# A change to a kernel

A Trainium2 kernel in Tile. Each change is traced through the code before it is run; then its result is given, and at the end why.

## The inputs

From the reference program:

~~~python
D_MODEL = 1024
BATCH = 1
SEQ = 512
DEPTH = 2
N_A_LAYERS = DEPTH // 2
N_B_LAYERS = DEPTH - N_A_LAYERS
CHUNK = 128
GMLP_WIDTH = 2 * D_MODEL
GMLP_GROUPS = 16
GMLP_GROUP_DIM = GMLP_WIDTH // GMLP_GROUPS
N_HEADS = 16
HEAD_DIM = D_MODEL // N_HEADS
Q_BLOCK = 128
FFN_HIDDEN = -(-8 * D_MODEL // (3 * 256)) * 256
EPS = 1e-6
kernel_name = "yoco_gmlp_fox_adaln_sandwich"
_drawn_inputs = setup_inputs
def setup_inputs(seed: int = 0) -> dict:
    key = jax.random.key(seed)
    ks = jax.random.split(key, 26)
    D, F, GW = D_MODEL, FFN_HIDDEN, GMLP_WIDTH
    def nrm(k, shape, scale):
        return jax.random.normal(k, shape, jnp.float32) * scale
    def gain(k, shape):
        return 1.0 + nrm(k, shape, 0.05)
    return {
        "x": nrm(ks[0], (BATCH, SEQ, D), 1.0),
        "c": nrm(ks[1], (BATCH, D), 1.0),
        "ada_w": nrm(ks[2], (DEPTH, D, 6 * D), 0.5 * D ** -0.5),
        "ada_b": nrm(ks[3], (DEPTH, 6 * D), 0.01),
        "pre_mix_g": gain(ks[4], (DEPTH, D)),
        "post_mix_g": gain(ks[5], (DEPTH, D)),
        "pre_ffn_g": gain(ks[6], (DEPTH, D)),
        "post_ffn_g": gain(ks[7], (DEPTH, D)),
        "ffn_w_gu": nrm(ks[8], (DEPTH, D, 2 * F), D ** -0.5),
        "ffn_w_down": nrm(ks[9], (DEPTH, F, D), F ** -0.5),
        "a_w_in": nrm(ks[10], (N_A_LAYERS, D, 2 * GW), D ** -0.5),
        "a_b_in": nrm(ks[11], (N_A_LAYERS, 2 * GW), 0.01),
        "a_ln_g": gain(ks[12], (N_A_LAYERS, GW)),
        "a_ln_b": nrm(ks[13], (N_A_LAYERS, GW), 0.01),
        "a_w_s": nrm(ks[14], (N_A_LAYERS, GMLP_GROUPS, CHUNK, CHUNK), 0.5 * CHUNK ** -0.5),
        "a_b_s": 1.0 + nrm(ks[15], (N_A_LAYERS, GMLP_GROUPS, CHUNK), 0.1),
        "a_w_out": nrm(ks[16], (N_A_LAYERS, GW, D), GW ** -0.5),
        "kv_ada_w": nrm(ks[17], (D, 2 * D), 0.5 * D ** -0.5),
        "kv_ada_b": nrm(ks[18], (2 * D,), 0.01),
        "kv_norm_g": gain(ks[19], (D,)),
        "kv_w": nrm(ks[20], (D, 2 * D + N_HEADS), D ** -0.5),
        "kv_b_f": jax.random.uniform(ks[21], (N_HEADS,), jnp.float32, 1.0, 5.0),
        "k_norm_g": gain(ks[22], (HEAD_DIM,)),
        "b_w_qg": nrm(ks[23], (N_B_LAYERS, D, 2 * D), D ** -0.5),
        "b_q_norm_g": gain(ks[24], (N_B_LAYERS, HEAD_DIM)),
        "b_w_o": nrm(ks[25], (N_B_LAYERS, D, D), D ** -0.5),
    }
def setup_inputs(seed=0):
    import zlib
    import numpy as np
    out = dict(_drawn_inputs(seed))
    spreads = {}
    factors = {'pre_mix_g': 2.991,
     'post_ffn_g': 2.765,
     'a_b_in': 8.0,
     'a_ln_g': 8.0,
     'a_ln_b': 55.33,
     'kv_ada_b': 8.0,
     'kv_norm_g': 4.006,
     'k_norm_g': 8.0,
     'b_q_norm_g': 6.878}
    for name, (base, spread) in spreads.items():
        noise = np.random.default_rng([zlib.crc32(name.encode()), seed]).standard_normal(out[name].shape)
        drawn = base * np.exp(spread * noise) if base else spread * noise
        out[name] = __import__('jax').numpy.asarray(drawn.astype(out[name].dtype))
    for name, factor in factors.items():
        out[name] = (out[name] * factor).astype(out[name].dtype)
    return out
~~~

## The kernel

This version passes the check below. Parts that the changes do not touch are left out, as marked.

~~~python
from collections import deque
from contextlib import ExitStack
import concourse.bass as bass
import concourse.tile as tile
from concourse import mybir
from concourse.masks import make_identity
from concourse._compat import with_exitstack
F32 = mybir.dt.float32
F32R = mybir.dt.float32r
I32 = mybir.dt.int32
BF16 = mybir.dt.bfloat16
AF = mybir.ActivationFunctionType
ALU = mybir.AluOpType
AX = mybir.AxisListType
PSUM = bass.MemoryType.PSUM
P = 128
D = 1024
S = 512
NT = S // P
KT = D // P
GW = 2048
NG = 16
FF = 2816
NF = FF // P
NH = 16
HD = 64
EPS = 1e-6
BIG = 1.0e30
RSQ_MAGIC = float(0x5F3759DF)
C_ADAB = 0
C_KVB = 96
C_PREM = 112
C_POSTM = 128
C_PREF = 144
C_POSTF = 160
C_KVG = 176
C_BS = 184
NCOL = 200
VF_W = (352, 344, 344)
VF_O = (0, 352, 696)
ORDER = (
    "f f B f f f g t1 C f t0 f f V t2 t3 s0 f s1 f f f v0 v1 H s2 s3 v2 z0 v3 f f",
    "f z1 f R L t1 t3 g f f t0 f t2 f T s0 s1 f f f f v0 s2 s3 v1 v2 v3",
)
TRANS_BANK = "aapp"
def f32(ap):
    return ap.bitcast(F32)
@with_exitstack
def tile_yoco_trunk(ctx: ExitStack, tc: tile.TileContext, x, c, cols, ada_t, kv_ada_t,
                    w_in0, w_in, b_in, ln_g, ln_b, ws_t, w_out, w_gu, w_down,
                    w_k, w_vf, w_q, w_gate, w_o, kqn, bf, out):
    nc = tc.nc
    sub, add, mul = ALU.subtract, ALU.add, ALU.mult
    TT, TS, STT = nc.vector.tensor_tensor, nc.vector.tensor_scalar, nc.vector.scalar_tensor_tensor
    ACT, MM = nc.scalar.activation, nc.tensor.matmul
    const = ctx.enter_context(tc.tile_pool(name="const", bufs=1))
    small = ctx.enter_context(tc.tile_pool(name="small", bufs=2))
    hp = ctx.enter_context(tc.tile_pool(name="hp", bufs=16))
    wp = ctx.enter_context(tc.tile_pool(name="wp", bufs=2))
    acc = ctx.enter_context(tc.tile_pool(name="acc", bufs=4, space=PSUM))
    aux = ctx.enter_context(tc.tile_pool(name="aux", bufs=2, space=PSUM))
    dram = ctx.enter_context(tc.tile_pool(name="dram", bufs=2, space=bass.MemoryType.DRAM))
    c_bc = const.tile([P, D], F32, name="c_bc")
    c_row = small.tile([1, D], F32, name="c_row", tag="t4", bufs=2)
    nc.sync.dma_start(c_row, c)
    colv = const.tile([P, NCOL], F32, name="colv")
    nc.sync.dma_start(colv, cols)
    xs = []
    def load_x(pool, **kw):
        for n in range(NT):
            xs.append(pool.tile([P, D], F32, name=f"x{n}", **kw))
            nc.sync.dma_start(xs[n], x[n * P:(n + 1) * P, :])
    ident = const.tile([P, P], F32, name="ident")
    make_identity(nc, ident)
    identr = const.tile([P, P], F32R, name="identr")
    nc.vector.tensor_copy(identr, ident)
    ones = const.tile([P, P], F32, name="ones")
    nc.vector.memset(ones, 1.0)
    ACT(c_row, c_row, AF.Silu)
    c_ps = [aux.tile([P, 512], F32, name="ps_s") for j in range(2)]
    for j in range(2):
        MM(c_ps[j], ones[0:1, :], c_row[:, j * 512:(j + 1) * 512], start=True, stop=True)
    def raw_tile():
        return wp.tile([P, 1024], F32, name="raw", tag="raw", bufs=3)
    def load_split(src, width=1024, lo_eng=nc.vector, pool=None, bufs=2, slot=1024, hi_eng=None,
                   tag=None):
        raw = raw_tile()
        nc.sync.dma_start(raw[:, :width], src)
        pool = pool or wp
        hi = pool.tile([P, slot], F32R, name="whi", tag=tag or "whi", bufs=bufs)
        if hi_eng is None:
            ACT(hi[:, :width], raw[:, :width], AF.Copy)
        else:
            hi_eng.tensor_copy(hi[:, :width], raw[:, :width])
        lo = pool.tile([P, slot], F32R, name="wlo", tag=tag or "wlo", bufs=bufs)
        lo_eng.tensor_tensor(lo[:, :width], raw[:, :width], f32(hi[:, :width]), sub)
        return hi, lo
    def cols_of(hl_, nw):
        return lambda j: tuple(t[:, j * nw:(j + 1) * nw] for t in hl_)
    def load_split_h(src):
        raw = raw_tile()
        nc.sync.dma_start(raw, src)
        parts = []
        for j in range(2):
            hi = hp.tile([P, S], F32R, name="hT")
            ACT(hi, raw[:, j * 512:(j + 1) * 512], AF.Copy)
            lo = hp.tile([P, S], F32R, name="hT")
            TT(lo, raw[:, j * 512:(j + 1) * 512], f32(hi), sub)
            parts.append((hi, lo))
        return lambda j: parts[j]
    def rsqrt(dst, s0, s1, width):
        m, t, q = (small.tile([P, 32], F32, name=f"rs_{i}", bufs=3)[:, :width] for i in range(3))
        if s1 is None:
            TS(m, s0, EPS, None, add)
        else:
            STT(m, s0, EPS, s1, add, add)
        TS(dst.bitcast(I32), m.bitcast(I32), -0.5, RSQ_MAGIC, mul, add)
        TT(t, dst, dst, mul)
        TT(t, t, m, mul)
        TS(q, t, 0.375, -1.25, mul, add)
        TT(q, q, t, mul)
        STT(dst, q, 1.875, dst, add, mul)
        TT(t, dst, dst, mul)
        STT(t, t, -0.5, m, mul, mul)
        STT(dst, t, 1.5, dst, add, mul)
    def rsqrt1(dst, s0, s1, width=1, keep=lambda ins: ins, between=lambda: None):
        m, t = (small.tile([P, 2], F32, name=f"rq_{i}", bufs=3)[:, :width] for i in range(2))
        if s1 is None:
            keep(TS(m, s0, EPS, None, add))
        else:
            STT(m, s0, EPS, s1, add, add)
        keep(ACT(t, m, AF.Sqrt))
        between()
        keep(nc.vector.reciprocal(dst, t))
        keep(TT(t, dst, dst, mul))
        keep(STT(t, t, -0.5, m, mul, mul))
        keep(STT(dst, t, 1.5, dst, add, mul))
    bg = deque()
    def run_bg(k=1):
        for _ in range(k):
            if bg:
                bg.popleft()()
    bgp = []
    def ada_block(src, dst):
        raw = bgp[-1].tile([P, 1024], F32, name="rawb", bufs=1) if bgp else raw_tile()
        nc.sync.dma_start(raw, src)
        nc.vector.tensor_tensor_reduce(raw, raw, c_bc, 1.0, 0.0, mul, add, dst)
    def ada_src(which, blk):
        kind, layer, j = which
        return kv_ada_t[j, blk] if kind == "kv" else ada_t[layer, j, blk]
    def ada_bias(which):
        kind, layer, j = which
        o = C_KVB + 8 * j if kind == "kv" else C_ADAB + 48 * layer + 8 * j
        return colv[:, o:o + 8]
    def pair_cols(name, w_scale, w_shift, c_gain):
        a = const.tile([P, KT], F32, name=f"A_{name}")
        b = const.tile([P, KT], F32, name=f"B_{name}")
        for blk in range(KT):
            bg.append(lambda blk=blk: ada_block(ada_src(w_scale, blk), a[:, blk:blk + 1]))
        for blk in range(KT):
            bg.append(lambda blk=blk: ada_block(ada_src(w_shift, blk), b[:, blk:blk + 1]))
        def fin():
            TT(a, a, ada_bias(w_scale), add)
            STT(a, a, 1.0, colv[:, c_gain:c_gain + 8], add, mul)
            TT(b, b, ada_bias(w_shift), add)
        bg.append(fin)
        return a, b
    def gate_row(name, w_gate_, c_gain, defer=False):
        g = const.tile([P, KT], F32, name=f"g_{name}")
        box = []
        for blk in range(KT):
            bg.append(lambda blk=blk: ada_block(ada_src(w_gate_, blk), g[:, blk:blk + 1]))
        def fin():
            TT(g, g, ada_bias(w_gate_), add)
            TT(g, g, colv[:, c_gain:c_gain + 8], mul)
            row = const.tile([P, D], F32, name="grow", tag="grow", bufs=1)
            box.append(row)
            d = dram.tile([1, D], F32, name="gd")
            nc.sync.dma_start(d.rearrange("o (p k) -> (o p) k", k=KT), g)
            nc.sync.dma_start(row, d.partition_broadcast(P))
        if defer:
            return box, fin
        bg.append(fin)
        return box
    edge = {}
    def behind_norm():
        es = ExitStack()
        for e in "AD":
            es.enter_context(tc.issue_after(edge[e].ins))
        return es
    def new_h():
        hh = [hp.tile([P, S], F32R, name="hT") for _ in range(2 * KT)]
        return hh[:KT], hh[KT:]
    def evac_h(h, kt, cs, src, a, b, full_eng, hi_eng, lo_eng, full=None):
        hi, lo = h[0][kt][:, cs], h[1][kt][:, cs]
        w = cs.stop - cs.start
        if full is None:
            full = small.tile([P, w], F32, name="hfull", tag="t2" if w == S else "hf", bufs=3 if w == S else 4)
        if full_eng is nc.scalar:
            edge["A"] = ACT(full, src, AF.Identity, bias=b[:, kt:kt + 1], scale=a[:, kt:kt + 1])
        else:
            edge["D"] = TS(full, src, a[:, kt:kt + 1], b[:, kt:kt + 1], mul, add)
        if hi_eng is nc.scalar:
            ACT(hi, full, AF.Copy)
        else:
            nc.vector.tensor_copy(hi, full)
        last = lo_eng.tensor_tensor(lo, full, f32(hi), sub)
        if lo_eng is nc.vector:
            edge["D"] = last
    def x_scaled(n, r):
        xr = small.tile([P, D], F32, name="xr", tag="t4", bufs=2)
        ACT(xr, xs[n], AF.Copy, scale=r[:, n:n + 1])
        return xr
    def prenorm_half(half, r, h, a, b, keep=None):
        xr = [x_scaled(2 * half + j, r) for j in range(2)]
        cs = slice(half * 256, half * 256 + 256)
        for kp in range(KT // 2):
            ps = aux.tile([P, 2, 256], F32, name="ps_x", tag="ps_s" if kp % 2 else "ps_t")
            for i in range(2):
                kt = 2 * kp + i
                for j in range(2):
                    nc.tensor.transpose(ps[:, i, j * P:(j + 1) * P], xr[j][:, kt * P:(kt + 1) * P], ident)
            for i in range(2):
                evac_h(h, 2 * kp + i, cs, ps[:, i, :], a, b, (nc.scalar, nc.vector)[kp % 2], nc.vector,
                       nc.vector if kp % 2 and i else nc.gpsimd)
            if keep is not None:
                nc.scalar.copy(keep[kp][:, :, cs], ps)
    def moving(srcs, kts, nw, lhs, evac, width=1024, tail=0, tail_load=None, groups=None,
               extra=None, n_bg=1):
        banks = {}
        npc = len(srcs)
        per = kts // npc
        def mms(i, n, piece):
            if n not in banks:
                banks[n] = acc.tile([P, 512], F32, name="acc")[:, :nw]
            for j in range(per):
                kt = i * per + j
                lh, ll = lhs(kt, n)
                wh, wl = piece(j)
                MM(banks[n], lh, wh, start=kt == 0, stop=False)
                MM(banks[n], lh, wl, start=False, stop=False)
                MM(banks[n], ll, wh, start=False, stop=kt == kts - 1)
        for i in range(npc - tail):
            piece = cols_of(load_split(srcs[i], width), nw)
            if extra:
                extra(i)
            run_bg(n_bg)
            for n in range(NT):
                mms(i, n, piece)
                if i == npc - 1:
                    evac(n, banks[n])
        if tail:
            held = []
            for i in range(npc - tail, npc):
                held.append((i, tail_load(i - (npc - tail), srcs[i])))
            for grp in groups or [[n] for n in range(NT)]:
                for i, piece in held:
                    for n in grp:
                        mms(i, n, piece)
                        if i == npc - 1:
                            evac(n, banks[n])
    def sumsq(src, dst):
        junk = small.tile([P, 512], BF16, name="junk", tag="junk", bufs=1)
        ACT(junk[:, :src.shape[-1]], src, AF.Square, scale=D ** -0.5, accum_out=dst)
    def first_half(y0, ss, row):
        def evac(n, ps):
            TT(y0[:, n, :], ps, row()[:, 0:512], mul)
            sumsq(ps, ss[:, 2 * n:2 * n + 1])
        return evac
    def residual(n, y0, ps, ss, row, sx, raw=1):
        sumsq(ps, ss[:, 2 * n + 1:2 * n + 2])
        y1 = small.tile([P, 512], F32, name="y1", bufs=1)
        r = small.tile([P, 1], F32, name="rpost")
        def gain():
            TT(y1, ps, row[:, raw * 512:raw * 512 + 512], mul)
# ... lines 276 to 285 left out
    def xrs(n, sx, r):
        rsqrt1(r[:, n:n + 1], sx[:, 2 * n:2 * n + 1], sx[:, 2 * n + 1:2 * n + 2])
    def hl(h):
        return lambda kt, n: (h[0][kt][:, n * P:(n + 1) * P], h[1][kt][:, n * P:(n + 1) * P])
    def down(src, td, qa, qb, fp, fd, row, done):
        H = 256
        NP = NF // 2
        TAIL = 4
        ss = fd.tile([P, 2 * NT], F32, name="ss")
        Z, X = ([acc.tile([P, 512], F32, name="acc") for _ in range(2)] for _ in range(2))
        Y, W = ([aux.tile([P, 512], F32, name="ps_x", tag=t) for _ in range(2)] for t in ("ps_t", "ps_s"))
        def held_tile(name, dt=F32):
            return fp.tile([P, 2, 512], dt, name=name, tag="qa", bufs=NP)
        def halves(*srcs):
            r = raw_tile()
            for z, sr in enumerate(srcs):
                nc.sync.dma_start(r[:, z * 512:z * 512 + 512], sr)
            return [r[:, z * 512:z * 512 + 512] for z in range(len(srcs))]
        def parts(w, held=False):
            if not held:
                hi, lo = (hp.tile([P, S], F32R, name="hT") for _ in range(2))
            else:
                q = held_tile("wq", F32R)
                hi, lo = q[:, 0], q[:, 1]
            ACT(hi, w, AF.Copy)
            TT(lo, w, f32(hi), sub)
            return hi, lo
        def parts_q(*qs, held=False):
            if held:
                q = fp.tile([P, 2, 512], F32R, name="qh", tag="qb", bufs=NP)
                hi, lo = q[:, 0], q[:, 1]
            else:
                hi, lo = (wp.tile([P, 1024], F32R, name=t, tag=t, bufs=2) for t in ("whi", "wlo"))
# ... lines 319 to 326 left out
        def prod(bank, a, w, start, stop):
            (ah, al), (wh, wl) = a, w
            MM(bank, ah, wh, start=start, stop=False, skip_group_check=True)
            MM(bank, ah, wl, start=False, stop=False, skip_group_check=True)
            MM(bank, al, wh, start=False, stop=stop, skip_group_check=True)
        def b21(i):
            return src[0, i, :, 512:]
        def b22(i):
            return src[1, i, :, 512:]
# ... lines 336 to 355 left out
        V = [aux.tile([P, 512], F32, name="ps_x", tag="ps_t") for _ in range(2)]
# ... lines 357 to 367 left out
        def second(t):
            n = 2 + t
            TT(uw[t], V[t].unsqueeze(1).broadcast_to([P, 2, 512]), uw[t], add)
            sumsq(uw[t][:, 1], ss[:, 2 * n:2 * n + 1])
            TT(uw[t][:, 1], uw[t][:, 1], g[:, 512:], mul)
            done(n, uw[t][:, 0], uw[t][:, 1], ss, g)
# ... lines 374 to 379 left out
        held = []
# ... lines 381 to 400 left out
    def weight_sums(src, i, td):
# ... lines 402 to 404 left out
        t13 = [small.tile([P, S], F32, name="t13", tag="t2", bufs=3) for _ in range(2)]
        t24 = small.tile([P, 2, S], F32, name="t24", tag="t4", bufs=2)
# ... lines 407 to 413 left out
    def ffn(layer, h, row, done, fast=False):
        H = 256
        with tc.tile_pool(name=f"ffn{layer}", bufs=1) as fp:
            if fast:
                qa, qb = [], []
                td = [dram.tile([P, 4, 512], F32, name=f"td{i}", bufs=1) for i in range(NF // 2)]
            FIRST = 3
            late, n_late = ("qb", NF // 2) if fast else ("hid", NF)
            hid = [[], []]
            def new_hid(m):
                if fast and m % 2 == 0:
                    for q, tag in ((qa, "qa"), (qb, "qb")):
                        q.append(fp.tile([P, 4, H], F32, name=tag, tag=tag, bufs=NF // 2))
                elif not fast:
                    t = fp.tile([P, 2, S], F32R, name="hid", bufs=NF)
                    for q in range(2):
                        hid[q].append(t[:, q])
            with tc.tile_pool(name=f"fw{layer}", bufs=2) as fw:
                bgp.append(fw)
                def prods(bank, w, cs, off):
                    hi, lo = w
                    o = bank[:, off:off + cs.stop - cs.start]
                    todo = [(kt, z) for kt in range(KT) for z in range(3)]
                    if cs.stop - cs.start < S:
                        todo.sort(key=lambda q: q[1] == 2)
                    for i, (kt, z) in enumerate(todo):
                        ks = slice(kt * P, kt * P + P)
                        MM(o, (hi, hi, lo)[z][:, ks], h[z == 1][kt][:, cs], start=i == 0, stop=i == 3 * KT - 1)
                def act(m, g, u, cs):
                    if cs.start == 0:
                        new_hid(m)
                    sg = fw.tile([P, S], F32, name="sg")[:, cs]
# ... lines 446 to 455 left out
                def sums(i):
                    a22, s1, s2, a11 = (qa[i][:, z] for z in range(4))
                    a21, s3, s4, a12 = (qb[i][:, z] for z in range(4))
                    for o, x0, x1, op in ((s1, a21, a22, add), (s2, s1, a11, sub), (s3, a11, a21, sub), (s4, a12, s2, sub)):
                        nc.gpsimd.tensor_tensor(o, x0, x1, op)
                ws = [[load_split(w_gu[layer, m, j], pool=(wp, fw, fp)[m], tag=(None, None, late)[m],
                                  bufs=(2, 2, n_late)[m]) for j in range(2)] for m in range(FIRST)]
                for half in range(2):
                    cs = slice(half * 256, half * 256 + 256)
                    for m in range(FIRST):
                        b = acc.tile([P, 512], F32, name="acc")
# ... lines 467 to 472 left out
                for m in range(FIRST, NF):
                    ps = []
                    for j in range(2):
                        w = load_split(w_gu[layer, m, j], pool=(wp, fw)[m % 2])
                        b = acc.tile([P, 512], F32, name="acc")
# ... lines 478 to 493 left out
            with tc.tile_pool(name=f"fd{layer}", bufs=1) as fd:
                y0 = fd.tile([P, NT, 512], F32, name="y0")
                ss = fd.tile([P, 2 * NT], F32, name="ss")
# ... lines 497 to 501 left out
    def boundary(sx, rst, box, a, b, keep=None):
        def done(n, ps, y0, ss, row):
            with tc.high_priority():
                residual(n, y0[:, n, :], ps, ss, row, sx)
                xrs(n, sx, rst)
                if n == 1:
                    box.append(new_h())
                if n % 2:
                    prenorm_half(n // 2, rst, box[0], a, b, keep() if keep else None)
        return done
    def startup():
        A = const.tile([P, KT], F32, name="A_m0")
        B = const.tile([P, KT], F32, name="B_m0")
        rst = const.tile([P, NT], F32, name="rst0")
        sx = const.tile([P, NT], F32, name="sx0")
        b1 = const.tile([P, KT], F32, name="b1")
        h = new_h()
        banks = []
        with tc.tile_pool(name="x0", bufs=1) as x0:
# ... lines 521 to 523 left out
            def ss_act(n):
                junk = small.tile([P, D], F32, name="junk0", tag="t4", bufs=2)
                pin(ACT(junk, xs[n], AF.Square, scale=D ** -0.5, accum_out=sx[:, n:n + 1]))
            def ss_dve(n):
                junk = small.tile([P, D], F32, name="junk0", tag="t4", bufs=2)
                pin(nc.vector.tensor_tensor_reduce(junk, xs[n], xs[n], 1.0 / D, 0.0, mul, add, sx[:, n:n + 1]))
            def cond(kt, j):
                raw = x0.tile([P, 1024], F32, name="raw0", bufs=6)
                nc.sync.dma_start(raw, ada_t[0, 1 - j, kt])
                pin(nc.vector.tensor_tensor_reduce(raw, raw, c_bc, 1.0, 0.0, mul, add, (A, B)[j][:, kt:kt + 1]))
            def weights(kt):
                ks = slice(kt, kt + 1)
                STT(A[:, ks], A[:, ks], b1[:, ks], colv[:, C_PREM + kt:C_PREM + kt + 1], add, mul)
                TT(B[:, ks], B[:, ks], ada_bias(("a", 0, 0))[:, ks], add)
                return load_split(w_in0[kt], lo_eng=nc.gpsimd, hi_eng=nc.vector)
            xt = x0.tile([P, KT, S], F32, name="xt")
            def to_xt(n, k4s=(0, 1)):
                for k4 in k4s:
                    ps = aux.tile([P, 4, P], F32, name="ps_x", tag=("ps_t", "ps_s")[(n + k4) % 2])
                    for i in range(4):
                        kt = 4 * k4 + i
                        nc.tensor.transpose(ps[:, i, :], xs[n][:, kt * P:(kt + 1) * P], ident)
                    pin(nc.scalar.copy(xt[:, 4 * k4:4 * k4 + 4, n * P:(n + 1) * P], ps))
            def c_half(j):
                pin(nc.scalar.copy(c_bc[:, j * 512:(j + 1) * 512], c_ps[j]))
            ss_act(0)
            tiny = small.tile([P, 1], F32, name="rpost")
# ... lines 551 to 568 left out
            for kt in range(KT):
                hi, lo = w
                if kt == 0:
                    ACT(h[0][0], xt[:, 0, :], AF.Identity, bias=B[:, 0:1], scale=A[:, 0:1])
                    full = small.tile([P, S], F32, name="hfull", tag="t2", bufs=3)
# ... lines 574 to 583 left out
                if kt == 0:
                    banks = [acc.tile([P, 512], F32, name="acc") for _ in range(4)]
                    banks += [aux.tile([P, 512], F32, name="ps_x", tag=t) for t in ("ps_t", "ps_s") for _ in range(2)]
# ... lines 587 to 601 left out
    A, B = pair_cols("f0", ("a", 0, 4), ("a", 0, 3), C_PREF)
    with tc.tile_pool(name="gm1", bufs=1) as g1:
      with tc.tile_pool(name="gm", bufs=1) as gp:
        vh = g1.tile([P, NG, NT, P], F32R, name="vh")
        vl = g1.tile([P, NG, NT, P], F32R, name="vl")
        bns = gp.tile([P, NT, 4, 6], F32, name="bns")
        ss = g1.tile([P, 2 * NT], F32, name="ss")
        def zchunk(j, stats, banks=None):
            bias = gp.tile([P, 512], F32, name="bias", bufs=2)
            nc.sync.dma_start(bias, b_in[:, j * 512:(j + 1) * 512].partition_broadcast(P))
            zt = gp.tile([P, NT, 512], F32, name="uv", tag="uv", bufs=5)
            def evac(n, ps):
                TT(zt[:, n, :], ps, bias, add)
                ACT(zt[:, n, :], zt[:, n, :], AF.Gelu_apprx_tanh)
                if stats:
                    nc.vector.bn_stats(bns[:, n, j - 4, :], zt[:, n, :])
# ... lines 618 to 625 left out
        mv = gp.tile([P, NT, 2], F32, name="mv")
        rstd = gp.tile([P, NT], F32, name="rstd")
# ... lines 628 to 630 left out
        def lnorm(j):
            gr = gp.tile([P, 512], F32, name="lng")
            nc.sync.dma_start(gr, ln_g[:, j * 512:(j + 1) * 512].partition_broadcast(P))
            br = gp.tile([P, 512], F32, name="lnb")
            nc.sync.dma_start(br, ln_b[:, j * 512:(j + 1) * 512].partition_broadcast(P))
            def tile_n(n):
                t = v[j][:, n, :]
                TS(t, t, mv[:, n, 0:1], rstd[:, n:n + 1], sub, mul)
                TT(t, t, gr, mul)
                TT(t, t, br, add)
                t4 = t.rearrange("p (g c) -> p g c", c=P)
                ACT(vh[:, 4 * j:4 * j + 4, n, :], t4, AF.Copy)
                TT(vl[:, 4 * j:4 * j + 4, n, :], t4, f32(vh[:, 4 * j:4 * j + 4, n, :]), sub)
# ... lines 644 to 646 left out
        def ws_prep(q):
            raw = raw_tile()
            nc.sync.dma_start(raw[:, :512], ws_t[:, q * 512:(q + 1) * 512])
            r3 = raw[:, :512].rearrange("s (g t) -> s g t", t=P)
            nc.gpsimd.affine_select(r3, r3, pattern=[[0, 4], [1, P]], compare_op=ALU.is_ge,
                                    fill=0.0, base=0, channel_multiplier=-1)
            hi = gp.tile([P, 4, P], F32R, name="wsh", bufs=2)
            lo = gp.tile([P, 4, P], F32R, name="wsl", bufs=2)
            ACT(hi, r3, AF.Copy)
            TT(lo, r3, f32(hi), sub)
            wsp[q] = (hi, lo)
        ys, ylast = {}, [None]
        def spatial(g):
            if g % 4 == 0:
                ws_prep(g // 4)
            hi, lo = wsp[g // 4]
            ps = aux.tile([P, NT, P], F32, name="ps_s")
            MM(ps, hi[:, g % 4], vh[:, g], start=True, stop=False)
            MM(ps, hi[:, g % 4], vl[:, g], start=False, stop=False)
            MM(ps, lo[:, g % 4], vh[:, g], start=False, stop=True)
            yt = gp.tile([P, NT, P], F32, name="ytok", bufs=2)
            ylast[0] = STT(yt, ps, colv[:, C_BS + g:C_BS + g + 1],
                u[g // 4][:, :, (g % 4) * P:(g % 4 + 1) * P], add, mul)
            ys[g] = yt
        def ytrans(g):
            ps = aux.tile([P, NT, P], F32, name="ps_t")
            for n in range(NT):
                nc.tensor.transpose(ps[:, n, :], ys[g][:, n, :], ident)
            ACT(vh[:, g], ps, AF.Copy)
            TT(vl[:, g], ps, f32(vh[:, g]), sub)
        banks = [None] * NT
        def wout0(g):
            if g % 2 == 0:
                wsp["w"] = load_split(w_out[0, g // 2])
                with tc.issue_after(ylast[0].ins):
                    run_bg(2)
            hi, lo = wsp["w"]
            cs = slice((g % 2) * 512, (g % 2) * 512 + 512)
            for n in range(NT):
                if g == 0:
                    banks[n] = acc.tile([P, 512], F32, name="acc")
# ... lines 688 to 699 left out
      xp = ctx.enter_context(tc.tile_pool(name="xp", bufs=1, side="right"))
      with tc.tile_pool(name="gmy", bufs=1) as gp:
        y0 = gp.tile([P, NT, 512], F32, name="y0")
# ... lines 703 to 706 left out
        rst = const.tile([P, NT], F32, name="rst1")
        sx = const.tile([P, 2 * NT], F32, name="sx1")
        hbox = []
        d0 = boundary(sx, rst, hbox, A, B)
        moving([w_out[1, i] for i in range(8)], NG, 512, lambda kt, n: (vh[:, kt, n, :], vl[:, kt, n, :]),
               lambda n, ps: d0(n, ps, y0, ss, g_m0[0]), tail=5,
               tail_load=lambda i, src: cols_of(load_split(src, pool=gp, bufs=5), 512),
               extra=lambda i: load_x(xp) if i == 2 else None)
    g_f0 = gate_row("f0", ("a", 0, 5), C_POSTF)
# ... lines 716 to 719 left out
    rst2 = const.tile([P, NT], F32, name="rst2")
    sx2 = const.tile([P, 2 * NT], F32, name="sx2")
    kbox = []
    kp = {}
    def keep():
        if not kp:
            kp["ctx"] = tc.tile_pool(name="attk", bufs=1, side="right")
            ap = kp["ctx"].__enter__()
            kp["t"] = [ap.tile([P, 2, S], F32, name=f"keep{i}") for i in range(4)]
        return kp["t"]
    ffn(0, hbox[0], lambda: (run_bg(100), g_f0[0])[1], boundary(sx2, rst2, kbox, Ak, Bk, keep))
    keep = kp["t"]
    with tc.tile_pool(name="att", bufs=1) as tp:
        v = tp.tile([P, NT, D], F32, name="v")
        kn, qn = ([tp.tile([P, NT, 512], F32, name=f"{s_}{j}", tag="qk", bufs=4) for j in range(2)] for s_ in "kq")
        fl = tp.tile([P, NT, NH], F32, name="fl")
        ss = tp.tile([P, 2 * NT], F32, name="ss")
        bfr = tp.tile([P, NH], F32, name="bfr")
        nc.sync.dma_start(bfr, bf.partition_broadcast(P))
        def evac_vf(j, n, ps):
            if j == 0:
                TT(fl[:, n, :], ps[:, :NH], bfr, add)
                nc.scalar.copy(v[:, n, 0:336], ps[:, NH:352])
            else:
                nc.scalar.copy(v[:, n, VF_O[j] - NH:VF_O[j] - NH + 344], ps)
        hk = hl(kbox[0])
        with tc.tile_pool(name="attw", bufs=6) as aw:
            def vf_src(j, i):
                return w_vf[i, :, 2 * VF_O[j]:2 * VF_O[j] + 2 * VF_W[j]]
            held = {}
            for j in range(2):
                for i in range(4):
                    w = VF_W[j]
                    held[j, i] = cols_of(load_split(vf_src(j, i), 2 * w, pool=aw if j or i > 1 else None,
                                                    bufs=6 if j or i > 1 else 2, slot=704 if j or i > 1 else 1024), w)
            for grp in ((0, 1), (2, 3)):
                for j in range(2):
                    banks = [acc.tile([P, 512], F32, name="acc") for _ in grp]
# ... lines 758 to 768 left out
        dT = [tp.tile([4 * NH, S], F32R, name=f"dT{z}") for z in range(2)]
        with tc.tile_pool(name="dtmp", bufs=1) as dt:
            ls = dt.tile([P, NT * NH], F32, name="ls")
            ea = dt.tile([P, NT * NH], F32, name="ea")
            sq = dt.tile([P, NT * NH], F32, name="sq")
            pl = dt.tile([P, NT * NH], F32, name="pl")
            flf = fl.rearrange("p n h -> p (n h)")
            ACT(ea, flf, AF.Abs)
            ACT(ea, ea, AF.Exp, scale=-1.0)
            TS(pl, ea, 2.0, None, add)
            nc.vector.reciprocal(pl, pl)
# ... lines 780 to 786 left out
            TT(pl, pl, ea, mul)
            STT(ls, flf, 0.0, pl, ALU.min, sub)
            tri = dt.tile([P, P], F32, name="tri")
            nc.gpsimd.memset(tri, 1.0)
            nc.gpsimd.affine_select(tri, tri, pattern=[[1, P]], compare_op=ALU.is_ge, fill=0.0,
                                    base=0, channel_multiplier=-1)
            psd = [aux.tile([P, NT, NH], F32, name="ps_s") for _ in range(2)]
            for t, w in zip(psd, (ones, tri)):
                MM(t.rearrange("p n h -> p (n h)"), w, ls, start=True, stop=True)
            tot = dt.tile([P, NT, NH], F32, name="tot")
# ... lines 797 to 799 left out
            dd = dt.tile([P, NT, NH], F32, name="dd")
            TT(dd, psd[1], tot, add)
            dq, dk = (dt.tile([P, NT, NH, 4], F32R, name=f"d{s_}") for s_ in "qk")
            one16 = ones[:, 0:NT * NH].rearrange("p (n h) -> p n h", h=NH)
            nc.vector.tensor_copy(dq[:, :, :, 0], dd)
            TT(dq[:, :, :, 1], dd, f32(dq[:, :, :, 0]), sub)
            for i in (2, 3):
                nc.vector.tensor_copy(dq[:, :, :, i], one16)
                nc.vector.tensor_copy(dk[:, :, :, i], f32(dq[:, :, :, i - 2]))
                TS(dk[:, :, :, i - 2], one16, -1.0, None, mul)
            for z, t in enumerate((dk, dq)):
                ps = aux.tile([P, NT, P], F32R, name="ps_t")
                for n in range(NT):
                    nc.tensor.transpose(ps[:4 * NH, n, :], t[:, n].rearrange("p h j -> p (h j)"), identr)
                nc.vector.tensor_copy(dT[z], f32(ps[:4 * NH].rearrange("p n c -> p (n c)")))
        kqr = tp.tile([P, 2, HD], F32, name="kqr")
        nc.sync.dma_start(kqr, kqn.rearrange("a b -> (a b)").unsqueeze(0).partition_broadcast(P))
        kq = tp.tile([P, HD], F32, name="kq")
        STT(kq, kqr[:, 0], -HD ** -0.5, kqr[:, 1], mul, mul)
        kqc = tp.tile([P, 1], F32, name="kqc")
        nc.vector.tensor_copy(kqr, kq.unsqueeze(1).broadcast_to([P, 2, HD]))
        ps = aux.tile([P, P], F32, name="ps_t")
        nc.tensor.transpose(ps, kqr.rearrange("p a d -> p (a d)"), ident)
        nc.vector.tensor_copy(kqc, ps[:, 0:1])
        def headnorm(dst, isq):
            s8 = tp.tile([P, NT, 8], F32, name="s8", bufs=2)
            r8 = tp.tile([P, NT, 8], F32, name="r8", bufs=2)
            def evac(n, ps, j):
                sqt = small.tile([P, 8, HD], F32, name="sqt", tag="t2", bufs=3)
                nc.scalar.copy(dst[j][:, n, :], ps)
                ACT(sqt, ps.rearrange("p (h d) -> p h d", d=HD), AF.Square, scale=HD ** -0.5)
                nc.vector.tensor_reduce(s8[:, n], sqt, AX.X, add)
                if n == NT - 1:
                    rsqrt(r8.rearrange("p n h -> p (n h)"), s8.rearrange("p n h -> p (n h)"), None, NT * 8)
                    for m in range(NT):
                        t3 = dst[j][:, m, :].rearrange("p (h d) -> p h d", d=HD)
                        (nc.gpsimd if isq and j else nc.vector).tensor_tensor(
                            t3, t3, r8[:, m].unsqueeze(2).broadcast_to([P, 8, HD]), mul)
            return evac
        ek, eq = headnorm(kn, False), headnorm(qn, True)
        for j in range(2):
            moving([w_k[j, i] for i in range(4)], KT, 512, hl(kbox[0]),
# ... lines 842 to 845 left out
        for kt in range(KT):
            if kt % 2 == 0:
                full2 = small.tile([P, 2, S], F32, name="full2", tag="t4", bufs=2)
            evac_h(h, kt, slice(0, S), keep[kt // 2][:, kt % 2, :], A1, B1, nc.scalar, nc.vector, nc.gpsimd,
                   full2[:, kt % 2, :])
        kp["ctx"].__exit__(None, None, None)
        outer = tp
        core = tc.tile_pool(name="att2", bufs=1)
        tp = core.__enter__()
        mask = tp.tile([P, S], F32, name="mask")
        nc.gpsimd.memset(mask, 0.0)
        nc.gpsimd.affine_select(mask[:, S - P:], mask[:, S - P:], pattern=[[-1, P]], compare_op=ALU.is_ge,
                                fill=BIG, base=0, channel_multiplier=1)
        sel = tp.tile([4, P], F32R, name="sel")
        selT = tp.tile([P, 4], F32R, name="selT")
        nc.vector.memset(f32(selT), 0.0)
        for e in range(2):
            for i in (e, 2 + e):
                nc.vector.memset(f32(selT[e * HD:(e + 1) * HD, i:i + 1]), 0.5)
        ps = aux.tile([P, P], F32R, name="ps_t")
        nc.tensor.transpose(ps[:4], selT, identr)
        nc.vector.tensor_copy(sel, f32(ps[:4]))
        pt3 = [tp.tile([P, 256], F32R, name=f"pt3_{a}") for a in range(2)]
        for a in range(2):
            nc.vector.memset(f32(pt3[a][:, 0:P]), 0.0)
        st = {}
        def pair(t, p_):
            return t[p_ // 4][:, :, p_ % 4 * P:(p_ % 4 + 1) * P]
        def flat(t):
            return t.rearrange("p n c -> p (n c)")
        def pin(ins):
            tc.keep_in_program_order(ins)
        fill = deque()
        def filler(k):
            for _ in range(k):
                if fill:
                    fill.popleft()()
        def gate_mm(p_):
            hi, lo = load_split(w_gate[p_], lo_eng=nc.gpsimd, hi_eng=nc.vector)
            box = []
            def step(kt, z):
                if not box:
                    box.append(acc.tile([P, 512], F32, name="acc"))
                cs = slice(kt * P, kt * P + P)
                pin(MM(box[0], (hi, hi, lo)[z][:, cs], h[z == 1][kt], start=kt + z == 0,
                       stop=kt == KT - 1 and z == 2))
                if kt == KT - 1 and z == 2:
                    ge = tp.tile([P, S], F32, name="ge", bufs=2)
                    pin(ACT(ge, box[0], AF.Tanh, scale=0.5))
                    st["ge", p_] = ge
            fill.extend(lambda kt=kt, z=z: step(kt, z) for kt in range(KT) for z in range(3))
        def prep_v(p_):
            cs2 = slice(p_ * P, (p_ + 1) * P)
            vv = tp.tile([P, NT, 4, HD], F32R, name="vv", bufs=2)
            v4 = v[:, :, cs2].rearrange("p n (h d) -> p n h d", d=HD)
            pin(ACT(vv[:, :, 0::3, :], v4, AF.Copy))
            pin(nc.gpsimd.tensor_tensor(vv[:, :, 1:3, :], v4, f32(vv[:, :, 0::3, :]), sub))
            st["vv", p_] = vv
            st["ls", p_] = tp.tile([P, NT, 2], F32, name="lsum", bufs=2)
        def stack(z, p_):
            ps = aux.tile([P, NT, P], F32, name="ps_z", tag=("ps_t", "ps_s")[z])
            for n in range(NT):
                pin(nc.tensor.transpose(ps[:, n, :], pair((kn, qn)[z], p_)[:, n, :], ident))
            for e in range(2):
                i = 2 * p_ + e
                hs = slice(e * HD, (e + 1) * HD)
                src = flat(ps)[hs]
                t1 = tp.tile([P, S], F32R, name=f"st{z}1", bufs=2)
                t2 = tp.tile([HD + 4, S], F32R, name=f"st{z}2", bufs=2)
                nc.sync.dma_start(f32(t2[HD:]), f32(dT[z][4 * i:4 * i + 4]))
                if z:
                    hi, dup, lo = (t1[HD:], t2[:HD], t1[:HD]) if e else (t2[:HD], t1[HD:], t1[:HD])
                    pin(ACT(hi, src, AF.Copy))
                    pin(TT(lo, src, f32(hi), sub))
                else:
                    hi, dup, lo = t1[hs], t1[(1 - e) * HD:(2 - e) * HD], t2[:HD]
                    pin(ACT(hi, src, AF.Copy, scale=kqc[hs]))
                    pin(STT(lo, src, kqc[hs], f32(hi), mul, sub))
                pin(nc.gpsimd.tensor_copy(dup, f32(hi)))
                st["kq"[z], i] = t1, t2
        def score(i, n):
            p_, e = divmod(i, 2)
            (k1, k2), (q1, q2) = st["k", i], st["q", i]
            ns = slice(n * P, n * P + P)
            w = (n + 1) * P
            wm = max(w, 256)
            ps = aux.tile([P, 512], F32, name="ps_s")
            pin(MM(ps[:, :wm], q1[:, ns], k1[:, :wm], start=True, stop=False))
            pin(MM(ps[:, :wm], q2[:, ns], k2[:, :wm], start=False, stop=True))
            t = tp.tile([P, w], F32, name=f"pr{n}")
            mn = small.tile([P, 1], F32, name="mn", bufs=4)
            pin(nc.vector.tensor_tensor_reduce(t, ps[:, :w], mask[:, S - w:], 1.0, BIG, add, ALU.min, mn))
            pin(ACT(t, t, AF.Exp, bias=mn, scale=-1.0, accum_out=st["ls", p_][:, n, e:e + 1]))
            st["pr", i, n] = t
        def trans(i, j):
            if TRANS_BANK[j] == "a":
                ps = acc.tile([P, 512], F32, name="acc")
            else:
                ps = aux.tile([P, 512], F32, name="ps_t")
            for n in range(j, NT):
                pin(nc.tensor.transpose(ps[:, n * P:(n + 1) * P], st["pr", i, n][:, j * P:(j + 1) * P], ident))
            lc = j * P
            if j == NT - 1:
                hi, lo, o, lc0 = pt3[0][:, P:], pt3[1][:, P:], pt3, 256
            else:
                o = [tp.tile([P, S - lc], F32R, name=f"pt{j}_{a}") for a in range(2)]
                hi, lo, lc0 = o[0], o[1], lc
            pin(ACT(hi, ps[:, lc:], AF.Copy))
            pin(TT(lo, ps[:, lc:], f32(hi), sub))
            st["pt", i, j] = o, lc0
        def pv(i, j):
            p_, e = divmod(i, 2)
            vv = st["vv", p_]
            if j == 0:
                st["po", i] = acc.tile([P, 512], F32, name="acc")
            po = st["po", i]
            o, lc = st.pop(("pt", i, j))
            for a in range(2):
                pin(MM(po[:, lc:], vv[:, j, 2 * e:2 * e + 2, :].rearrange("p a d -> p (a d)"), o[a],
                       start=j + a == 0, stop=j == NT - 1 and a == 1))
        def gather(i):
            p_, e = divmod(i, 2)
            hs, ot = (slice(e_ * HD, (e_ + 1) * HD) for e_ in (e, 1 - e))
            o, po3 = out_cols(p_), st.pop(("po", i)).rearrange("p (n c) -> p n c", c=P)
            pin(nc.scalar.copy(o[hs], po3[ot]))
            pin(TT(o[hs], o[hs], po3[hs], add))
        def inv_rows(p_):
            rl = small.tile([P, NT, 2], F32, name="rl")
            pin(nc.vector.reciprocal(rl, st.pop(("ls", p_))))
            r4 = small.tile([P, NT, 4], F32R, name="r4")
            pin(nc.vector.tensor_copy(r4[:, :, 0:2], rl))
            pin(TT(r4[:, :, 2:4], rl, f32(r4[:, :, 0:2]), sub))
            st["r4", p_] = r4
        def inv_trans(p_):
            r4 = st.pop(("r4", p_))
            ps = aux.tile([P, NT, P], F32R, name="ps_t")
            for n in range(NT):
                pin(nc.tensor.transpose(ps[:4, n, :], r4[:, n, :], identr))
            rt = small.tile([4, S], F32R, name="rt", tag="t2", bufs=3)
            pin(nc.scalar.copy(rt, f32(flat(ps[:4]))))
            st["rt", p_] = rt
        def inv_bc(p_):
            pb = aux.tile([P, 512], F32, name="ps_s")
            pin(MM(pb, sel, st.pop(("rt", p_)), start=True, stop=True))
            ge = st["ge", p_]
            pin(STT(ge, ge, 1.0, pb, add, mul))
        oh, ol = [], []
        def out_cols(p_):
            return v[:, :, p_ * P:(p_ + 1) * P]
        def close(p_, eng=nc.gpsimd):
            o = out_cols(p_)
            pin(eng.tensor_tensor(o, o, st.pop(("ge", p_)).rearrange("p (n c) -> p n c", c=P), mul))
        def close_hl(p_, eng=nc.gpsimd):
            o = out_cols(p_)
            if p_ % 4 == 0:
                for t in (oh, ol):
                    t.append(outer.tile([P, NT, 512], F32R, name="oh", tag="qk", bufs=4))
            pin(nc.vector.tensor_copy(pair(oh, p_), o))
            pin(eng.tensor_tensor(pair(ol, p_), o, f32(pair(oh, p_)), sub))
        moving([w_q[0, i] for i in range(4)], KT, 512, hl(h), lambda n, ps: eq(n, ps, 0), n_bg=0)
        prep_v(0)
        def first(i):
            if i == 2:
                stack(0, 0)
                stack(1, 0)
            if i == 3:
                for n in range(NT):
                    score(0, n)
        moving([w_q[1, i] for i in range(4)], KT, 512, hl(h), lambda n, ps: eq(n, ps, 1), n_bg=0, extra=first)
        gate_mm(0)
        for i in range(NH):
            p_, e = divmod(i, 2)
            nx, more = i + 1 < NH, p_ + 1 < NH // 2
            for tok in ORDER[e].split():
                z = int(tok[1:] or 0)
                tok = tok[0]
                if tok == "f":
                    filler(1)
                elif tok == "z" and more:
                    stack(z, p_ + 1)
                elif tok == "s" and nx:
                    score(i + 1, z)
                elif tok == "t":
                    trans(i, z)
                elif tok == "v":
                    pv(i, z)
                elif tok == "g" and i:
                    gather(i - 1)
                elif tok == "B" and p_:
                    inv_bc(p_ - 1)
                elif tok == "C" and p_:
                    close(p_ - 1)
                elif tok == "H" and p_ > 1:
                    close_hl(p_ - 2)
                elif tok == "V" and more:
                    prep_v(p_ + 1)
                elif tok == "L" and more:
                    gate_mm(p_ + 1)
                elif tok == "R":
                    inv_rows(p_)
                elif tok == "T":
                    inv_trans(p_)
            if i == NH - 1:
# ... lines 1049 to 1055 left out
        with tc.tile_pool(name="wo", bufs=1) as wo:
            y0 = wo.tile([P, NT, 512], F32, name="y0")
            rst3 = const.tile([P, NT], F32, name="rst3")
            sx3 = const.tile([P, 2 * NT], F32, name="sx3")
# ... lines 1060 to 1062 left out
            def po(kt, n):
                return tuple(pair(t, kt)[:, n, :] for t in (oh, ol))
            held = [[cols_of(load_split(w_o[j, i], pool=(wp, wo)[int(i > 1 or j)], bufs=2 if not j and i < 2 else 6), 512)
                     for i in range(4)] for j in range(2)]
            for grp in ((0, 1), (2, 3)):
                for j in range(2):
                    for n in grp:
                        bank = acc.tile([P, 512], F32, name="acc")
# ... lines 1071 to 1081 left out
    def store(n, ps, y0, ss, row):
        residual(n, y0, ps, ss, row, None, 0)
    ffn(1, fbox[0], lambda: (run_bg(100), g_f1[0])[1], store, True)
def kernel(**inputs):
# ... lines 1086 to 1090 left out
    I = {k: np.asarray(v) for k, v in inputs.items()}
    def colize(a):
        return a.reshape(-1, P).T
    def moving_pieces(w, nw=512):
        k, n = w.shape
        t = w.reshape(k // 256, 2, P, n // nw, nw)
        return t.transpose(3, 0, 2, 1, 4).reshape(n // nw, k // 256, P, 2 * nw)
    def stationary_pieces(w):
        k, n = w.shape
        return w.reshape(k // P, P, n // P, P).transpose(2, 1, 0, 3).reshape(n // P, P, k)
    def vf_pieces(w):
        outp = []
        for o, wd in zip(VF_O, VF_W):
            outp.append(moving_pieces(w[:, o:o + wd], wd)[0])
        return np.concatenate(outp, axis=2)
    ada = I["ada_w"].reshape(2, D, 6, KT, P).transpose(0, 2, 3, 4, 1).copy()
# ... lines 1107 to 1110 left out
    def spread(a):
        return a.reshape(-1, P, KT).transpose(0, 2, 1)
# ... lines 1113 to 1117 left out
    gu = I["ffn_w_gu"]
    w_gu = np.stack([np.stack([stationary_pieces(gu[l][:, :FF]), stationary_pieces(gu[l][:, FF:])], axis=1)
                     for l in range(2)])
    kvw = I["kv_w"]
    vf = np.concatenate([kvw[:, 2 * D:], kvw[:, D:2 * D]], axis=1)
    qg = I["b_w_qg"][0]
    arrs = {
# ... lines 1125 to 1136 left out
        "w_gu": w_gu,
        "w_down": np.stack([moving_pieces(I["ffn_w_down"][l]) for l in range(2)]),
        "w_k": moving_pieces(kvw[:, :D]),
        "w_vf": vf_pieces(vf),
        "w_q": moving_pieces(qg[:, :D]),
        "w_gate": stationary_pieces(qg[:, D:]),
        "w_o": moving_pieces(I["b_w_o"][0]),
        "kqn": np.stack([I["k_norm_g"].reshape(HD), I["b_q_norm_g"].reshape(HD)]),
        "bf": I["kv_b_f"].reshape(1, NH),
    }
    nc = _bacc.Bacc("TRN2", target_bir_lowering=False, num_devices=1, dynamic_dma_scratch_size=1024)
    feed, args = {}, []
    for name, a in arrs.items():
        a = np.ascontiguousarray(a)
        feed[f"in_{name}"] = a
        args.append(nc.dram_tensor(f"in_{name}", a.shape, _mybir.dt.from_np(a.dtype), kind="ExternalInput").ap())
    o = nc.dram_tensor("out_0", (S, D), F32, kind="ExternalOutput").ap()
# ... lines 1154 to 1158 left out
~~~

## The check

Each version is built for the chip and then run in the instruction-level simulator with its race detector on. The run must end, and the outputs must be finite and agree with the reference within bounds. A version can fail by a data race, a semaphore race, a deadlock, NaN or inf, wrong values, a read of memory that it has not written, or a refusal by the build. The simulator fills memory that was never written with NaN and refuses most reads of bytes that still belong to an earlier tile. Tile gives a tile its slot at its first write; tiles of one tag take their slots in the order in which the code first writes them, while other ready work may be reordered; a deadlock over slots is found when the kernel is built.

## Change 1, to the kernel above

~~~diff
--- before.py
+++ after.py
@@ -39,8 +39,8 @@
 VF_W = (352, 344, 344)
 VF_O = (0, 352, 696)
 ORDER = (
-    "f f B f f f g t1 C f t0 f f V t2 t3 s0 f s1 f f f v0 v1 H s2 s3 v2 z0 v3 f f",
-    "f z1 f R L t1 t3 g f f t0 f t2 f T s0 s1 f f f f v0 s2 s3 v1 v2 v3",
+    "s0 s1 s2 f f s3 B t3 t2 t1 t0 g f f f f C f f f f Z f V f f f f f v0 v1 L v2 v3",
+    "R f t2 t0 f t1 f f t3 H f g f f T f s0 v0 s1 v1 s2 s3 v2 v3",
 )
 TRANS_BANK = "aapp"
 def f32(ap):
@@ -881,7 +881,7 @@
                 if fill:
                     fill.popleft()()
         def gate_mm(p_):
-            hi, lo = load_split(w_gate[p_], lo_eng=nc.gpsimd, hi_eng=nc.vector)
+            hi, lo = load_split(w_gate[p_], lo_eng=nc.gpsimd, hi_eng=nc.gpsimd)
             box = []
             def step(kt, z):
                 if not box:
@@ -898,31 +898,33 @@
             cs2 = slice(p_ * P, (p_ + 1) * P)
             vv = tp.tile([P, NT, 4, HD], F32R, name="vv", bufs=2)
             v4 = v[:, :, cs2].rearrange("p n (h d) -> p n h d", d=HD)
-            pin(ACT(vv[:, :, 0::3, :], v4, AF.Copy))
+            pin(nc.gpsimd.tensor_copy(vv[:, :, 0::3, :], v4))
             pin(nc.gpsimd.tensor_tensor(vv[:, :, 1:3, :], v4, f32(vv[:, :, 0::3, :]), sub))
             st["vv", p_] = vv
             st["ls", p_] = tp.tile([P, NT, 2], F32, name="lsum", bufs=2)
-        def stack(z, p_):
-            ps = aux.tile([P, NT, P], F32, name="ps_z", tag=("ps_t", "ps_s")[z])
-            for n in range(NT):
-                pin(nc.tensor.transpose(ps[:, n, :], pair((kn, qn)[z], p_)[:, n, :], ident))
+        def stack(p_):
+            src = []
+            for t, tag in ((kn, "ps_t"), (qn, "ps_s")):
+                ps = aux.tile([P, NT, P], F32, name="ps_z", tag=tag)
+                for n in range(NT):
+                    pin(nc.tensor.transpose(ps[:, n, :], pair(t, p_)[:, n, :], ident))
+                src.append(flat(ps))
             for e in range(2):
                 i = 2 * p_ + e
-                hs = slice(e * HD, (e + 1) * HD)
-                src = flat(ps)[hs]
-                t1 = tp.tile([P, S], F32R, name=f"st{z}1", bufs=2)
-                t2 = tp.tile([HD + 4, S], F32R, name=f"st{z}2", bufs=2)
-                nc.sync.dma_start(f32(t2[HD:]), f32(dT[z][4 * i:4 * i + 4]))
-                if z:
-                    hi, dup, lo = (t1[HD:], t2[:HD], t1[:HD]) if e else (t2[:HD], t1[HD:], t1[:HD])
-                    pin(ACT(hi, src, AF.Copy))
-                    pin(TT(lo, src, f32(hi), sub))
-                else:
-                    hi, dup, lo = t1[hs], t1[(1 - e) * HD:(2 - e) * HD], t2[:HD]
-                    pin(ACT(hi, src, AF.Copy, scale=kqc[hs]))
-                    pin(STT(lo, src, kqc[hs], f32(hi), mul, sub))
-                pin(nc.gpsimd.tensor_copy(dup, f32(hi)))
-                st["kq"[z], i] = t1, t2
+                hs, ot = slice(e * HD, (e + 1) * HD), slice((1 - e) * HD, (2 - e) * HD)
+                (k1, q1), (k2, q2) = ([tp.tile([w, S], F32R, name=f"{s_}{j}", bufs=2) for s_ in "kq"]
+                                      for j, w in ((1, P), (2, HD + 4)))
+                for z, t in enumerate((k2, q2)):
+                    nc.sync.dma_start(f32(t[HD:]), f32(dT[z][4 * i:4 * i + 4]))
+                qh, qd = (q1[HD:], q2[:HD]) if e else (q2[:HD], q1[HD:])
+                k, q = (x[hs] for x in src)
+                pin(ACT(k1[hs], k, AF.Copy, scale=kqc[hs]))
+                pin(ACT(qh, q, AF.Copy))
+                pin(STT(k2[:HD], k, kqc[hs], f32(k1[hs]), mul, sub))
+                pin(TT(q1[:HD], q, f32(qh), sub))
+                pin(nc.gpsimd.tensor_copy(k1[ot], f32(k1[hs])))
+                pin(nc.gpsimd.tensor_copy(qd, f32(qh)))
+                st["k", i], st["q", i] = (k1, k2), (q1, q2)
         def score(i, n):
             p_, e = divmod(i, 2)
             (k1, k2), (q1, q2) = st["k", i], st["q", i]
@@ -932,7 +934,7 @@
             ps = aux.tile([P, 512], F32, name="ps_s")
             pin(MM(ps[:, :wm], q1[:, ns], k1[:, :wm], start=True, stop=False))
             pin(MM(ps[:, :wm], q2[:, ns], k2[:, :wm], start=False, stop=True))
-            t = tp.tile([P, w], F32, name=f"pr{n}")
+            t = tp.tile([P, w], F32, name=f"pr{n}", bufs=2)
             mn = small.tile([P, 1], F32, name="mn", bufs=4)
             pin(nc.vector.tensor_tensor_reduce(t, ps[:, :w], mask[:, S - w:], 1.0, BIG, add, ALU.min, mn))
             pin(ACT(t, t, AF.Exp, bias=mn, scale=-1.0, accum_out=st["ls", p_][:, n, e:e + 1]))
@@ -1000,14 +1002,13 @@
             if p_ % 4 == 0:
                 for t in (oh, ol):
                     t.append(outer.tile([P, NT, 512], F32R, name="oh", tag="qk", bufs=4))
-            pin(nc.vector.tensor_copy(pair(oh, p_), o))
+            pin(eng.tensor_copy(pair(oh, p_), o))
             pin(eng.tensor_tensor(pair(ol, p_), o, f32(pair(oh, p_)), sub))
         moving([w_q[0, i] for i in range(4)], KT, 512, hl(h), lambda n, ps: eq(n, ps, 0), n_bg=0)
         prep_v(0)
         def first(i):
             if i == 2:
-                stack(0, 0)
-                stack(1, 0)
+                stack(0)
             if i == 3:
                 for n in range(NT):
                     score(0, n)
@@ -1021,8 +1022,8 @@
                 tok = tok[0]
                 if tok == "f":
                     filler(1)
-                elif tok == "z" and more:
-                    stack(z, p_ + 1)
+                elif tok == "Z" and more:
+                    stack(p_ + 1)
                 elif tok == "s" and nx:
                     score(i + 1, z)
                 elif tok == "t":
~~~

### Trace

1. The diff, hunk by hunk.
 - `ORDER`: both strings are rewritten, `z0`/`z1` become one `Z`, and `H` and `L` change parity. It touches acc and aux PSUM slots and `st`.
 - `gate_mm`: the hi split moves from Vector to GpSimd (tags whi, wlo).
 - `prep_v`: the hi copy moves from Scalar to GpSimd (tag vv).
 - `stack`: one call now builds K and Q, with tags k1, q1, k2, q2 at bufs=2 and one tile each of ps_t and ps_s.
 - `score`: `pr{n}` gets bufs=2.
 - `close_hl`: the hi copy moves to `eng`.
 - `first` and the dispatch call `stack(0)` and `stack(p_ + 1)`.

2. Filler counts. `gate_mm` queues 8 × 3 = 24 steps. The new even string has 2 before `B`, 4 before `C`, 4 before `Z`, 1 before `V` and 5 after it: 16, all before `L`. The odd string has 1+1+2+1+2+1 = 8. At i=0, 16 of gate 0 are consumed, then `L` appends 24, leaving 32. At i=1 eight more finish gate 0 and its Tanh writes `st["ge", 0]`. At i=14 sixteen of gate 7 run, and at i=15 the last eight. The first reader of ge(p) is `B` in the next even trip, so the key exists.

3. acc has 4 banks. At i=2, box(1) opens at the first `f`, po(1) is live until `g`, and `t1`, `t0` take one bank each (`TRANS_BANK` is "aapp"): 4 in all. The t banks are freed by their own ACT and TT, which wait for no later token. Then `g` frees po(1) and `v0` takes po(2). At i=3: box(1), po(2), t0, t1, again 4. After `g` and the last `f`, box and po(2) are free and `v0` takes po(3). At i=15 the pattern is the same. No fifth live bank is asked for.

4. aux has 2 slots per tag. Could `stack` hold both tags while something needs more? It takes one ps_t (kn) and one ps_s (qn), and all eight consumers sit in the same call. The preceding `B` and score tiles end in consumers issued earlier. `t3` and `t2` in ps_t are drained by their own ACT/TT. `inv_trans` takes one. No cycle.

5. `pr{n}` slots. score(0) fills slot one of each. At i=0, `s0..s3` write score(1) into slot two before `t3 t2 t1 t0` read `st["pr", 0, n]`. With one slot this would be circular on PE. At i=1 all t tokens read pr(1) before `s0` writes score(2). At i=2, pr(2) is live and score(3) takes the other slot. Two slots suffice, at i=14 too; at i=15 `nx` is false.

6. k1/q1/k2/q2 slots. Heads 0 and 1 hold both. `Z` at i=0 needs two fresh ones for heads 2 and 3. score(0) came from `first`, and score(1) from the start of i=0, ahead of `Z`. Both old sets are therefore released by PE work earlier in program order. The sync DMAs into `t[HD:]` wait on that same earlier work. The same holds at i=12 for heads 14 and 15; at i=14 `more` is false.

7. Contents, e=0: `k1[0:64]` = hi, `k1[64:]` = copy, `k2[:64]` = lo; `qh` = `q2[:64]`, `qd` = `q1[64:]`, `q1[:64]` = lo. The product q1·k1 gives lo·hi + hi·hi, and q2·k2 gives hi·lo plus the four dT rows. e=1: `k1[64:]` = hi with its copy below, `qh` = `q1[64:]`, `qd` = `q2[:64]`, and `q1[:64]` = lo. The sum is the same. Tuple unpacking gives (k1,q1) from j=1 at width 128 and (k2,q2) from j=2 at width 68. `hs` has the right half of each PSUM source. All 68 rows of k2 and q2 are written before score: 64 by engines and 4 by DMA.

8. Engine legality. The moved copies `tensor_copy(vv[:, :, 0::3, :], v4)`, `eng.tensor_copy(pair(oh, p_), o)` and the gate hi read and write SBUF only, so the PSUM page's ban on GpSimd is not met. The PSUM readers in `stack` stay on Scalar and Vector. `STT(k2[:HD], k, kqc[hs], f32(k1[hs]), ...)` has one PSUM tensor input, within the one-input limit. Shapes in `prep_v` are [P,4,2,64] on both sides.

9. GpSimd to GpSimd pairs. The Trainium skill (GPSIMD engine reference) warns that a later Pool instruction may read stale bytes which another core wrote. In `prep_v` and the gate split each reader uses the same partitions as its writer, and every one of these is a tracked tile dependency for which semaphores are generated. `tensor_copy(k1[ot], f32(k1[hs]))` crosses cores, but its source comes from ACT, also tracked. Closed.

10. lsum and the inverse chain. `R` at i=1 pops `st["ls", 0]`. score(1), its last writer, ran at i=0. score(2) at i=1 uses `st["ls", 1]`, made by `V` at i=0. `T` pops r4 after `R`; `B` at i=2 pops rt. `g` at i=2 gathers head 1 before `C` multiplies with ge. At i=14 `C` closes pair 6, and at i=15 `H` closes the hi/lo of pair 5. Pairs 6 and 7 of `close_hl` remain, which is what the old strings also left; the tail for i=NH-1 is among the omitted lines.

11. qk slots. kn0, kn1, qn0, qn1 fill all four. `close_hl(0)` opens oh and ol at i=5. The last readers of kn0 and qn0 are the transposes of `stack(3)`, run by `Z` at i=4, so two slots are free. `close_hl(4)` at i=13 follows `stack(7)` at i=12, which frees kn1 and qn1. `H` reads columns of pair p_-2 that `C` closed in the even trip of p_-1. Closed.

12. vv, pt and weights. vv(p_+1) at `V` takes the slot of vv(p_-1), whose `v3` ended in the trip before. pt0..pt2 have one slot each, but every t token of trip i+1 follows `v3` of trip i. pt3's first P columns keep their zeros. `L` at i=2 wants a third whi; gate 0 finished at i=1. With mn at bufs=4, each tile is drained by its own Exp.

13. Space. pr grows by (128+256+384+512)·4 = 5120 bytes. The printed tiles live here: const ≈ 11.3 KB, small ≈ 23.2 KB, hp 32768, wp 28672, xp 16384, att ≈ 54.9 KB, att2: 2048+512+32+2048+4096+8192+64+16384+10240+9216 = 52832. The sum is about 220.1 KB. ffn(0), which builds in the passing code, holds the same five common pools (≈ 112.3 KB) plus hid 22·4096 = 90112 and fw's whi/wlo 16384, rawb 4096 and sg 4096, about 227.0 KB. The new total stays roughly 7 KB under a peak already shown to fit.

14. Weighing. No place yields a fault. The riskiest new access is score(i+1) writing `pr{n}` at the head of the even trip while pr(i) is unread; `bufs=2` closes it. Next is the merged `stack` overwriting both heads' operands, closed by `s0..s3` standing before `Z`. Residual doubt lies in the omitted tail and in scheduling over slots. The forecast is a pass.

Verdict before the run: it passes the check (chance of passing: 88 in 100).

### Result

The version passed the check. It also gave the right result on a Trainium2 chip.

## Why change 1 passed

A near version deadlocked:

~~~text
DeadlockException: Deadlock detected!
Tile k2_6785 (needed by I-6787, InstDMACopy from kernel.py::918) is waiting for a slot of tag 'k2' (without tag= or offset=, a tile's tag is its name) of pool 'att2' (bufs=2); all of that tag's slots are held by k2_6563, k2_6773.
Tile q2_6786 (needed by I-6788, InstDMACopy from kernel.py::918) is waiting for a slot of tag 'q2' (without tag= or offset=, a tile's tag is its name) of pool 'att2' (bufs=2); all of that tag's slots are held by q2_6564, q2_6774.
[cut]
~~~

From that version to this one:

~~~diff
--- before.py
+++ after.py
@@ -935,5 +935,5 @@
             pin(MM(ps[:, :wm], q1[:, ns], k1[:, :wm], start=True, stop=False))
             pin(MM(ps[:, :wm], q2[:, ns], k2[:, :wm], start=False, stop=True))
-            t = tp.tile([P, w], F32, name=f"pr{n}")
+            t = tp.tile([P, w], F32, name=f"pr{n}", bufs=2)
             mn = small.tile([P, 1], F32, name="mn", bufs=4)
             pin(nc.vector.tensor_tensor_reduce(t, ps[:, :w], mask[:, S - w:], 1.0, BIG, add, ALU.min, mn))
~~~

The new even string of `ORDER` puts `s0 s1 s2 … s3` before `t3 t2 t1 t0`. So score(i+1) writes `pr0`..`pr3` while the tiles of score(i) are still unread. `bufs=2` on `pr{n}` gives score(i+1) its own slots. In odd trips every `t` comes before `s0`, so two slots are enough.

The near version lacked only that `bufs=2`. By the code, the `tensor_tensor_reduce` of `s0` at i=0 then waits for the `pr0` slot of score(0). That slot's reader is a transpose pinned behind the score matmuls. `s0` and `s1` hold both `ps_s` banks, so the matmuls of `s2` cannot start and the transposes are never reached.

The printed part of the message names `k2` and `q2`, not `pr`; the rest is cut. The waiting `k2_6785` is likely head 3's in the `Z` of i=0. Its holders are likely `k2_6563` (head 1, still to be read by score(1)) and `k2_6773` (head 2, allocated in the same `stack`). The `k2` wait is thus a consequence.

The deciding rule comes from the code: a tile kept past the next write of its tag needs a second slot when its reader is pinned behind work that waits for that write. Operand slots survive in this version because `s0`..`s3` stand before `Z`, so both old heads are released.

The trace in hindsight. The forecast was right. Step 5 decided it: it saw score(1) written before pr(0) is read and said one slot "would be circular on PE"; the near run deadlocked. Step 6 covers the `k2`/`q2` slots that the message names.

Recounted and correct: 16 + 8 = 24 fillers, four acc banks, 5120 bytes of `pr` growth, 52832 bytes for att2.

Step 9 is false in "crosses cores": Q7 cores are counted from the operand's start partition, so row j of `k1[hs]` and of `k1[ot]` fall to the same core.

Step 10 left the tail for i = NH-1 open, since its lines are left out; the pass settles that doubt and the one about scheduling over slots.

To carry over. When a reordered schedule writes the next head's tiles before the current head's are read, count the live tiles of each tag against `bufs`. The first lines of a deadlock message may name a later tag than the one that is short.
